# A change to a kernel

A Trainium2 kernel in raw Bass. Each change is traced through the code before it is run; then its result is given, and at the end why.

## The inputs

From the reference program:

~~~python
D_MODEL = 1024
BATCH = 1
SEQ = 256
DEPTH = 1
HEAD_DIM = 64
MIX_WIDTH = D_MODEL
FOX_WIDTH = MIX_WIDTH // 2
SB_WIDTH = MIX_WIDTH - FOX_WIDTH
N_FOX_HEADS = FOX_WIDTH // HEAD_DIM
N_SB_HEADS = SB_WIDTH // HEAD_DIM
IN_PROJ_WIDTH = 3 * FOX_WIDTH + 3 * SB_WIDTH + N_FOX_HEADS
Q_BLOCK = 128
N_MEM = 256
N_XATTN_HEADS = 4
XATTN_HEAD_DIM = D_MODEL // N_XATTN_HEADS
N_GROUPS = 4
EXPERTS_PER_GROUP = 4
N_EXPERTS = N_GROUPS * EXPERTS_PER_GROUP
TOP_K_IN_GROUP = 2
D_FF_EXPERT = D_MODEL // 4
EPS = 1e-6
DEPTH_2 = 2
GRID_W = 64
CTX_LEN = 256
F_GROUPS = 4
F_GROUP_DIM = D_MODEL // 16
F_WIDTH = F_GROUPS * F_GROUP_DIM
M_HEADS = 4
M_HEAD_DIM = 3 * D_MODEL // 32
M_WIDTH = M_HEADS * M_HEAD_DIM
M_CHUNK = 64
K_CONV = 5
A_HEADS = 4
A_NOPE = 64
A_ROPE = 32
A_V = 3 * D_MODEL // 32
A_WIDTH = A_HEADS * A_V
Q_LORA = D_MODEL // 4
KV_LORA = D_MODEL // 8
ROPE_THETA = 10000.0
MLP_HIDDEN = 4 * D_MODEL
MIX_WIDTH_2 = F_WIDTH + M_WIDTH + A_WIDTH
_drawn_inputs = setup_inputs
def setup_inputs(seed=0):
    out = dict(first_inputs(seed))
    for name, value in second_inputs(seed + 1).items():
        if name != "x":
            out[name + "_2"] = value
    return out
def setup_inputs(seed=0):
    import zlib
    import numpy as np
    out = dict(_drawn_inputs(seed))
    spreads = {}
    factors = {'norm_fox_out': 2.827,
     'norm_sb_out': 2.868,
     'norm_xattn': 8.0,
     'norm_mem': 8.0,
     'norm_ffn': 3.016,
     'b_router_group': 64.0,
     'b_router_expert': 6.702,
     'norm_final': 2.692,
     'g_norm1_2': 8.0,
     'g_norm2_2': 4.611,
     'g_mlstm_2': 27.814,
     'g_q_norm_2': 8.0,
     'g_kv_norm_2': 8.0}
    for name, (base, spread) in spreads.items():
        noise = np.random.default_rng([zlib.crc32(name.encode()), seed]).standard_normal(out[name].shape)
        drawn = base * np.exp(spread * noise) if base else spread * noise
        out[name] = __import__('jax').numpy.asarray(drawn.astype(out[name].dtype))
    for name, factor in factors.items():
        out[name] = (out[name] * factor).astype(out[name].dtype)
    return out
~~~

## The kernel

This version passes the check below. Parts that the changes do not touch are left out, as marked.

~~~python
from contextlib import ExitStack
import numpy as np
import concourse.bass as bass
from concourse import mybir
F32 = mybir.dt.float32
F32R = mybir.dt.float32r
ALU = mybir.AluOpType
ACT = mybir.ActivationFunctionType
AX_X = mybir.AxisListType.X
P = 128
D = 1024
KT = D // P
T = 256
TB = T // P
NF = 8
HD = 64
NX = 4
NE = 16
NL = 2
MH = 4
MD = 96
# ... lines 22 to 28 left out
AHEAD = 3
CTX, LAT, ALL = slice(0, T), slice(T, 2 * T), slice(0, 2 * T)
N_QK, N_V, N_XKV, N_SQ = 16, 8, 16, 8
N_MOE = 6 * NE
N_IN2, N_OUT2, N_UPDN = 8 + 4 + 4 + 2 + 1 + 2, 8, 64
# ... lines 34 to 45 left out
MC = MT // 2
# ... lines 47 to 51 left out
for _l in range(NL):
# ... lines 53 to 56 left out
for _name, _n in _COLS:
# ... lines 58 to 63 left out
NORM_LIST = [("mix", 4, 2), ("mem", 4, 2), ("fox", 2, 2), ("sb", 2, 2), ("xattn", 4, 2), ("ffn", 4, 2), ("ctx", 4, 2),
             ("n1_0", 4, 2), ("fin1", 4, 2)]
for _l in range(NL):
# ... lines 67 to 69 left out
    NORM_LIST += [(f"n2_{_l}", 8, 1)]
NORM_LIST += [("fin2", 8, 1)]
LOOPED = ("n1_1", "fin2")
NORM, SQ_AT, ADD_AT, STEPS, HALVES = {}, {}, {}, {}, {}
_sq = _add = 0
# ... lines 75 to 87 stand in the diff
    U_AT[_name] = _at
    _at += _n
_HEAD_STEPS = (6, 7, 8, 9)
V_AT, V_N = {}, {}
_at = 0
for _name, _n in U_STEPS:
    V_AT[_name] = _at
# ... lines 95 to 102 stand in the diff
def normed(name):
    if name in V_N:
        return "u_v", V_AT[name] + V_N[name]
    if name == "fin1":
        return "fin1_tile", KT
    return "norm_out", OUT_NORMS.index(name) + 1
N_UNIT = 2 * NE
UNIT_TURN = 4
N_TURN = 3 * UNIT_TURN
MOE_TURNS = N_UNIT // UNIT_TURN - 1
# ... lines 113 to 128 left out
UNITS = [("fox", h, None) for h in range(NF)] + [("xat", h, None) for h in range(NX)]
for _l in range(NL):
# ... lines 131 to 139 left out
    def add(self, phase, count, engine, counted=True):
# ... lines 141 to 143 left out
    def number(self, phase, j=0):
        return self.first[phase] + j
    def full(self, n):
        return self.counted[: n + 1].count(True)
    def emptied(self, n):
        engine = self.engines[n]
        if engine.startswith("mlstm"):
            return "ml_sum", MH * (int(engine[-1]) + 1)
        return f"job_emptied_{engine}", self.engines[: n + 1].count(engine)
JOBS = Jobs()
# ... lines 154 to 157 left out
for _l in range(NL):
# ... lines 159 to 166 left out
def build(nc, w_stream, mod_stream, c_rows, ml_dram, gate_dram, table_in, small_in, x_in, mem_in, ctx_in, out):
    with ExitStack() as stack:
        sems = {}
        def S(name):
            if name not in sems:
                sems[name] = stack.enter_context(nc.semaphore(name))
            return sems[name]
# ... lines 174 to 184 left out
        res = at("res", [P, KT, 2 * T], take(KT * 2 * T))
        uh_at = take(KT * 2 * T)
        uh = at("uh", [P, KT, 2 * T], uh_at, F32R)
        ul_at = take(KT * 2 * T)
        ul = at("ul", [P, KT, 2 * T], ul_at, F32R)
        uv = at("uv", [P, KT, 2 * T], ul_at)
        sq_at = take(5 * 512)
        sq = at("sq", [P, 5, 512], sq_at)
# ... lines 193 to 199 left out
        rstd = at("rstd", [P, 2 * T], take(2 * T))
        small = at("small", [P, 256], take(256))
        modv = at("modv", [P, 192], take(192))
        gmod = at("gmod", [P, 2 * NL, 16], take(64))
# ... lines 204 to 243 left out
        hh = at("hh", [P, MC, 512], w0, F32R)
        hl = at("hl", [P, MC, 512], w0 + 8192, F32R)
# ... lines 246 to 256 left out
        bank = [pair[i // 2][:, 512 * (i % 2):512 * (i % 2) + 512] for i in range(8)]
# ... lines 258 to 266 left out
        def tab(name, rows=P):
            a, n = COL[name]
            return table[0:rows, a:a + n]
# ... lines 270 to 272 left out
        ident, ones = tab("ident"), tab("ones")
# ... lines 274 to 292 left out
            def link(self, ins):
                ins.then_inc(self.sem, 1)
                self.n += 1
                self.eng.wait_ge(self.sem, self.n if self.more is None else self.more + self.n)
# ... lines 297 to 301 left out
        def full(eng, phase, j=0):
            n = JOBS.number(phase, j)
            eng.wait_ge(S("job_full"), JOBS.full(n))
            return bank[n % 4]
        def emptied(ins, engine):
            ins.then_inc(S(f"job_emptied_{engine}"), 1)
        def wait_emptied(eng, phase, j):
            sem, count = JOBS.emptied(JOBS.number(phase, j))
            eng.wait_ge(S(sem), count)
# ... lines 311 to 441 left out
        def _(act):
            ch = Chain(act, "act_step")
            hi_at = [0]
# ... lines 445 to 449 left out
            def split(to):
                while hi_at[0] <= min(to, N_PIECES - 1):
                    n = hi_at[0]
                    hi_part(n % RING, 16 * (n // RING + 1), n - 3 if n >= RING else None)
                    hi_at[0] += 1
# ... lines 455 to 458 left out
            def square(name, t, src, p, n, after=True):
                if t == 0 and name not in LOOPED:
                    dst = sq[0:p, 3, 0:n]
                else:
                    dst = sq[0:p, t % 2, 0:n]
                    if t >= 3:
                        act.wait_ge(S("norm_add"), ADD_AT[name] + t - 2)
                if len(src.shape) == 3:
                    dst = dst.rearrange("p (a t) -> p a t", a=src.shape[1])
                act.activation(dst, src, ACT.Square).then_inc(S("norm_sq"), 1)
            def root(name, p, n, width, dst=None, eps=None):
                i = NORM[name]
                act.wait_ge(S("norm_ms"), i + 1)
                if i and name not in ("ctx", "n1_0", "fin1"):
                    sem, count = normed(NORM_LIST[i - 1][0])
                    act.wait_ge(S(sem), count)
                dst = rstd[0:p, 0:n] if dst is None else dst
# ... lines 476 to 481 stand in the diff
                for hi, v, bias in parts:
                    if bias is None:
                        last = act.activation(hi, v, ACT.Copy)
                    else:
                        last = act.activation(hi, v, ACT.Identity, bias=bias)
                last.then_inc(S("u_h"), 1)
# ... lines 488 to 648 left out
            def weighted_square(t):
# ... lines 650 to 653 left out
                for j in range(2):
                    last = act.activation(dst[:, j * T:(j + 1) * T], res[:, 2 * t + j, LAT], ACT.Square,
                                          scale=gsum[:, 2 * t + j:2 * t + j + 1])
                last.then_inc(S("norm_sq"), 1)
# ... lines 658 to 669 left out
            def round_mod(l, k2):
                first = l * 48 + (0 if k2 == 0 else 24)
                name = f"n{k2 + 1}_{l}"
                for k in range(KT):
                    parts = []
                    for which, cols in ((0, LAT), (1, CTX)):
                        if which and (k2 == 1 and l == NL - 1 or k2 == 0 and l == 0):
                            continue
                        c = 2 * (first + k) + which
                        parts.append((uh[:, k, cols], uv[:, k, cols], modv[:, c:c + 1]))
                    round_u(name, k, parts)
            for l in range(NL):
# ... lines 682 to 690 stand in the diff
                        for t in range(4):
                            square("fin1", t, res[:, 2 * t:2 * t + 2, LAT], P, 512)
                    if l == 0 and j == 5:
                        root("fin1", P, T, D, sq[:, 2, 0:T])
# ... lines 695 to 801 left out
                def exps(h, kb):
                    t = 4 * (l * MH + h) + kb
                    for d in range(2):
                        if kb >= 2 or l == 0:
                            act.wait_ge(S("ml_arg"), ml_args(l, h, kb, d))
                        else:
                            act.wait_ge(S(f"rb_in{h}_{kb}"), 16 * (l + 1))
# ... lines 809 to 811 left out
                        act.activation(sq[:, 2 * (kb % 2) + d, c], rb(l, h, kb % 2, c)[:, d, :], ACT.Exp,
                                       bias=gcol[:, d, kb, h:h + 1]).then_inc(S("ml_e"), 1)
# ... lines 814 to 823 left out
                        head_squares(h - 1)
                    if kb == 2 and h:
                        head_scale(h - 1)
                head_round(MH - 2)
# ... lines 828 to 843 stand in the diff
                    h0 = (2 * l + half) * MC
                    split(pu + AHEAD - 1)
                    with act.Fori(0, MC // 4) as i:
                        for j in range(4):
                            split_turn(i, 4, pu, j + AHEAD, j + AHEAD)
                            act.wait_ge(S("job_full"), i * 4 + (f0 + j))
# ... lines 850 to 852 left out
                            act.activation(r, bank[(b0 + j) % 4][:, 0:n], ACT.Relu).then_inc(
# ... lines 854 to 857 left out
                            act.activation(hh[:, bass.ds(i * 4 + j, 1), 0:n].rearrange("p a b -> p (a b)"), r,
                                           ACT.Square).then_inc(S("hid_hi"), 1)
                    hi_at[0] = pu + MC + AHEAD
                    pd = pu + MC
                    if half == 0:
                        with act.Fori(0, 4) as i:
# ... lines 864 to 870 stand in the diff
                                act.wait_ge(S("job_emptied_dve"), i * 2 + (b1 + j))
                                act.wait_ge(S("norm_add"), i * 2 + ADD_AT[nxt] + j - 1)
                                c = ALL if l == 0 else LAT
                                src = res[:, bass.ds(i * 2 + j, 1), c] if fixed is None else res[:, 2 * fixed + j, c]
                                if fixed is None:
                                    src = src.rearrange("p a b -> p (a b)")
                                act.activation(sq[:, j, 0:n], src, ACT.Square).then_inc(S("norm_sq"), 1)
# ... lines 878 to 887 stand in the diff
        def _(pe):
            begun = []
            def mm(*operands, **flags):
                ins = pe.matmul(*operands, **flags)
                if begun:
                    begun.clear()
                    ins.then_inc(S("piece_used"), 1)
                return ins
            def claim(phase, j=0):
                n = JOBS.number(phase, j)
                if n >= 4:
                    sem, count = JOBS.emptied(n - 4)
                    pe.wait_ge(S(sem), count)
                return bank[n % 4]
            def parts(n):
                pe.wait_ge(S("w_lo"), n + 1)
                if n:
                    begun.append(n)
            def parts_turn(i, per, n):
                pe.wait_ge(S("w_lo"), i * per + (n + 1))
                begun.append(n)
            def prod(o, n, j, xh, xl, start, stop, m=P, nr=P, **flags):
                h, lo = (w[0:nr, n % RING, j * P:j * P + m] for w in (wh, wl))
                mm(o, h, xh, start=start, stop=False, **flags)
                mm(o, h, xl, start=False, stop=False, **flags)
                return mm(o, lo, xh, start=False, stop=stop, **flags)
# ... lines 914 to 918 left out
            def finish(ins):
                ins.then_inc(S("job_full"), 1)
            def turn_over(count, b):
                for _ in range(count):
                    pe.matmul(bank[b], spin[:, 0:P], spin[:, :], start=True, stop=True)
            def norm(name, p, n):
# ... lines 925 to 927 left out
                if name in LOOPED:
                    pe.wait_ge(S("norm_add"), ADD_AT[name] + steps)
                elif steps > 2:
                    pe.wait_ge(S("norm_add"), ADD_AT[name] + steps - 2)
                else:
                    pe.wait_ge(S("norm_sq"), SQ_AT[name] + steps)
                slots = [3] if name in LOOPED or steps == 1 else [3, (steps - 1) % 2]
                for slot in slots:
                    if slot != 3:
                        pe.wait_ge(S("norm_sq"), SQ_AT[name] + steps)
                    for j in range(HALVES[name]):
                        last = mm(norm_bank(name)[0:p, 0:n], ones[0:p, 0:p], sq[0:p, slot, j * n:(j + 1) * n],
# ... lines 940 to 945 stand in the diff
                    pe.wait_ge(S("w_lo"), n + 3)
                for k in ks:
                    pe.wait_ge(S("u_l"), U_AT[ready] + k + 1)
                    for j, (o, m, cc, begins, signal) in enumerate(outs):
                        if k == KT - 1 and j:
                            begun.append(n + j)
                        last = prod(o, n + j, k, uh[:, k, cc], ul[:, k, cc], k == 0 and begins, k == KT - 1, m=m,
                                    skip_group_check=True)
                        if k == KT - 1 and signal:
                            last.then_inc(S(signal), 1)
            def linear(phase, j, n, cols, first=0, ready=None):
                b = bank[JOBS.number(phase, j) % 4] if first else claim(phase, j)
                for m in range(first, 2):
                    parts(n + m)
                    for k in range(KT):
                        if ready and m == 0:
                            pe.wait_ge(S("u_l"), U_AT[ready] + (k // 2 if ready == "xo" else k) + 1)
# ... lines 963 to 972 left out
            def token_major(phase, j, n, c0):
                b = claim(phase, j)
                for p in range(2):
                    parts(n + p)
                    for tb in range(TB):
                        for k in range(4):
                            t = slice(c0 + tb * P, c0 + (tb + 1) * P)
                            last = prod_t(b[:, tb * T:(tb + 1) * T], n + p, k * T, T, uh[:, 4 * p + k, t],
                                          ul[:, 4 * p + k, t], p + tb + k == 0, p == 1 and k == 3,
                                          skip_group_check=True)
# ... lines 983 to 1179 left out
            for b in y_banks:
                for k in range(2):
                    mm(b[:, k * T:(k + 1) * T], hidl[:, 1, 0:P], uh[:, k, LAT], start=(k == 0), stop=False,
                       skip_group_check=True)
# ... lines 1184 to 1191 left out
            pe.wait_ge(S("norm_rstd"), NORM["ctx"] + 1)
# ... lines 1193 to 1196 left out
            for k in range(UNIT_TURN - 1):
                gate_up(MOE_TURNS, k + 1, S_MOE + 2 + 3 * k)
                down(MOE_TURNS, k, S_MOE + 4 + 3 * k)
            down(MOE_TURNS, UNIT_TURN - 1, S_MOE + N_TURN - 1, final=True)
            for l in range(NL):
# ... lines 1202 to 1209 stand in the diff
                    parts(p)
                    for k in range(KT):
                        last = prod(b[0:width, 0:w], p, k, uh[:, k, cc], ul[:, k, cc], k == 0, k == KT - 1, m=width)
                    finish(last)
                if l == 0:
# ... lines 1215 to 1217 left out
                    pe.wait_ge(S("w_lo"), p0 + 2)
                    def half(ready, cc, j, k):
                        o, m, _ = outs[j]
                        pe.wait_ge(S("u_l"), U_AT[ready] + k + 1)
                        return prod(o[:, cc], p0 - 1 + j, k, uh[:, k, cc], ul[:, k, cc], k == 0, k == KT - 1, m=m,
                                    skip_group_check=True)
# ... lines 1224 to 1232 left out
                    for k in range(KT):
                        for j in range(3):
                            if k == KT - 1 and j:
                                begun.append(p0 - 1 + j)
                            last = half("n1_0", LAT, j, k)
                            if k == KT - 1:
# ... lines 1239 to 1247 stand in the diff
                    tiles_of(f"mqk_{l}", j, p0 + j, MD if j < 7 else P, cols if j < 4 else ALL)
                banks = [claim(f"mv_{l}", j) for j in range(4)]
                for s in range(4):
                    parts(p0 + 8 + s)
# ... lines 1252 to 1372 left out
                def output(b, m, k):
                    if m < 2:
                        pe.wait_ge(S("u_l"), U_AT[f"y_{l}"] + (k + 1 if k < MH else k + 3))
# ... lines 1376 to 1380 left out
                pe.wait_ge(S("w_lo"), s + 2)
# ... lines 1382 to 1384 left out
                    if k == 4:
                        head_turn(MH - 1)
                turn_over(TAIL_SPIN[l], 5)
                for m in range(2):
# ... lines 1389 to 1408 stand in the diff
                            last = prod(b[:, 0:n], pu + 3, k, uh[:, k, cols], ul[:, k, cols], k == 0, k == KT - 1)
                        finish(last)
                    with pe.Fori(1 if half == 0 else 0, MC // 4) as i:
                        for j in range(4):
                            parts_turn(i, 4, pu + j)
                            pe.wait_ge(S("job_emptied_dve"), e_dve - (j == 0))
# ... lines 1415 to 1417 left out
                                            k == 0, k == KT - 1)
                            last.then_inc(S("job_full"), 1)
                    pd = pu + MC
                    b0 = JOBS.number(f"dn{name}_{l}")
# ... lines 1422 to 1428 stand in the diff
                                parts_turn(i, 4, pd + 2 * m + part)
                                for k in range(8):
                                    if part and m == 0 and k in (0, 4, 6, 7):
                                        pe.wait_ge(S("hid_lo"), ready + MC // 2 + {0: 4, 4: 6, 6: 7, 7: 8}[k])
                                    last = prod(bank[(b0 + m) % 4][:, 0:n],
# ... lines 1434 to 1439 stand in the diff
            ch = Chain(dve, "dve_step")
            tt, ts, stt = dve.tensor_tensor, dve.tensor_scalar, dve.scalar_tensor_tensor
            lo_at = [0]
            def lo_part(s, count):
                dve.wait_ge(S("w_hi"), count)
                tt(wl[:, s, :], ring[:, s, :], wh[:, s, :].bitcast(F32), ALU.subtract).then_inc(S("w_lo"), 1)
            def split(to):
                while lo_at[0] <= min(to, N_PIECES - 1):
                    lo_part(lo_at[0] % RING, lo_at[0] + 1)
                    lo_at[0] += 1
# ... lines 1450 to 1452 left out
            def add_square(name, t, p, n):
                if t == STEPS[name] - 1:
                    return
                dve.wait_ge(S("norm_sq"), SQ_AT[name] + t + 1)
                if t > 1:
                    dve.wait_ge(S("norm_add"), ADD_AT[name] + t - 1)
                tt(sq[0:p, 3, 0:n], sq[0:p, 3, 0:n], sq[0:p, t % 2, 0:n], ALU.add).then_inc(S("norm_add"), 1)
# ... lines 1460 to 1462 left out
            def rest(name, i, parts):
                dve.wait_ge(S("u_h"), U_AT[name] + i + 1)
                for lo, v, hi, shift in parts:
                    if shift is None:
                        last = tt(lo, v, hi.bitcast(F32), ALU.subtract)
                    else:
                        last = stt(lo, v, shift, hi.bitcast(F32), ALU.add, ALU.subtract)
                last.then_inc(S("u_l"), 1)
            def norm(name, steps):
# ... lines 1472 to 1757 left out
            dve.tensor_copy(modv[:, 2 * N_MOD - 4:2 * N_MOD], macc[:, 0:4]).then_inc(S("macc_out"), 1)
# ... lines 1759 to 1791 left out
            def mod_bias(l):
                m0 = 32 if l == 0 else 0
                m = modv[:, 2 * N_MOD * l + m0:2 * N_MOD * (l + 1)]
                ch.link(tt(m, m, tab("b_mod")[:, 2 * N_MOD * l + m0:2 * N_MOD * (l + 1)], ALU.add))
                for k2 in range(2 * l == 0, 2):
                    c = 2 * (l * 48 + 8 + 24 * k2)
                    ch.link(stt(gmod[:, 2 * l + k2, :], modv[:, c:c + 16], 1.0, tab(f"g{k2 + 1}_{l}"),
                                ALU.add, ALU.mult))
            def norm_mod(l, k2):
# ... lines 1801 to 1804 left out
                for k in range(KT):
                    vals, lows = [], []
                    for which, cols in ((0, LAT), (1, CTX)):
# ... lines 1808 to 1811 left out
                        else:
                            vals.append((uv[:, k, cols], res[:, k, cols], g[:, 2 * k + which:2 * k + which + 1],
                                         rstd[:, cols.start - off:cols.stop - off]))
                        c = 2 * (first + k) + which
# ... lines 1816 to 1826 stand in the diff
                    dve.wait_ge(S("ml_g_full"), l + 1)
                    ri, rf = slice(32 * d, 32 * d + MH), slice(64 + 32 * d, 64 + 32 * d + MH)
                    ts(rows[d][:, 0, :], bank[4][ri, :], bg[ri, :], None, ALU.add)
                    ts(rows[d][:, 1, :], bank[4][rf, :], bg[rf, :], None, ALU.add).then_inc(S("ml_f"), 1)
# ... lines 1831 to 1983 left out
                def gated(l, m, b, chunk):
                    for which, cc in ((1, CTX), (0, LAT)):
                        if l and which:
                            continue
                        c = 2 * (l * 48 + 8 * chunk + m) + which
# ... lines 1989 to 2004 stand in the diff
                for half, name in enumerate("ab"):
                    pu = p0 + N_IN2 + N_OUT2 + half * 32
                    h0 = (2 * l + half) * MC
                    split(pu + AHEAD - 1)
                    g0 = N_MOD + 24 * half
                    kept = MOE_TURNS + 2 + 8 * half
                    def late_one(i, j):
# ... lines 2012 to 2015 left out
                        if j == 0:
                            dve.wait_ge(S("macc_out"), i + kept)
                        mod_last(1, j % 2, 0, macc[:, j:j + 1]).then_inc(S("mod_used"), 1)
                    def late_one_keep(i):
                        dve.wait_ge(S("mod_used"), i * 4 + (g0 + 4))
                        dve.tensor_copy(modv[:, bass.ds(i * 8 + (2 * N_MOD + 32 + 32 * half), 8)]
                                        .rearrange("p (a b) -> p a b", b=2)[:, :, 0:1],
                                        macc[:, 0:4].rearrange("p (a b) -> p a b", b=1)).then_inc(S("macc_out"), 1)
                    def late_two(i, j):
                        g = g0 + 16 + j
                        dve.wait_ge(S(f"mod_in{j}"), i * 16 + 16 * (g // 2 + 1))
                        dve.wait_ge(S("mod_used"), i * 2 + g)
                        if j == 0:
                            dve.wait_ge(S("macc_out"), i + (kept + 4))
                        dot(1, j, 1, macc[:, 2 * j + 1:2 * j + 2], pair[2][:, :])
                        mod_last(1, j, 0, macc[:, 2 * j:2 * j + 1]).then_inc(S("mod_used"), 1)
                    def late_two_keep(i):
                        dve.wait_ge(S("mod_used"), i * 2 + (g0 + 18))
                        dve.tensor_copy(modv[:, bass.ds(i * 4 + (2 * N_MOD + 16 * half), 4)],
                                        macc[:, 0:4]).then_inc(S("macc_out"), 1)
# ... lines 2036 to 2048 left out
                    pd = pu + MC
                    nxt = ("n1_1" if l == 0 else "fin2") if half else None
                    b0, f0 = JOBS.number(f"dn{name}_{l}"), JOBS.full(JOBS.number(f"dn{name}_{l}"))
                    if nxt:
                        dve.wait_ge(S("hid_lo"), 2 + MC * (2 * l + half + 1))
                        ch.link(dve.memset(sq[:, 3, :], 0.0))
                    ends = nxt and l == NL - 1
                    def down_turn(i, fixed=None):
                        for j in range(2):
                            dve.wait_ge(S("job_full"), i * 2 + (f0 + j))
# ... lines 2059 to 2071 left out
                            last.then_inc(S("job_emptied_dve"), 1)
                            if l == 0:
                                late_two(i, j)
                        if l == 0:
                            late_two_keep(i)
                        if nxt:
                            for j in range(2):
# ... lines 2079 to 2085 stand in the diff
                    if ends:
# ... lines 2087 to 2096 stand in the diff
                stt(res[:, j, LAT], res[:, j, LAT], g[:, j:j + 1], rstd[:, 0:T], ALU.mult,
                    ALU.mult).then_inc(S("fin2_tile"), 1)
def pack(inputs):
    f = {k: np.asarray(v) for k, v in inputs.items()}
    def fm(w, c0, c1, width=P, at=0):
# ... lines 2102 to 2107 left out
    def moving(w, c0, c1, k, width):
        out = []
        for c in range(c0, c1, width):
            for g in range(KT // k):
                t = np.zeros((P, PIECE), np.float32)
                part = w[g * k * P:(g + 1) * k * P, c:c + width].reshape(k, P, width).transpose(1, 0, 2)
# ... lines 2114 to 2147 left out
        for half in range(2):
# ... lines 2149 to 2179 left out
        for half in range(2):
# ... lines 2181 to 2207 left out
        for k2 in (1, 2):
# ... lines 2209 to 2239 left out
~~~

## The check

Each version is built for the chip and then run in the instruction-level simulator with its race detector on. The run must end, and the outputs must be finite and agree with the reference within bounds. A version can fail by a data race, a semaphore race, a deadlock, NaN or inf, wrong values, a read of memory that it has not written, or a refusal by the build. The simulator fills memory that was never written with NaN and refuses most reads of bytes that still belong to an earlier tile. The race detector takes semaphore waits and drains, with what follows from them, as order. Queue order serves between TensorE's matmuls and transposes, except in the row-tile case below; on another engine it does not order a compute instruction's write after an earlier compute instruction's read, whatever the distance. It also counts as data races, when nothing orders them, two engines on one PSUM bank and 32-partition quadrant, reads included; two matmuls from different row tiles of one tiling mode into one bank and quadrant; and two Pool instructions in which different Q7 cores both read or both write the same 16 partitions, the cores being counted from each operand's start partition. A wait on an engine's compute instruction covers its earlier compute instructions. Most reads of SBUF or PSUM bytes last written under another tensor's name are refused, padding included.

## Change 1, to the kernel above

~~~diff
--- before.py
+++ after.py
@@ -75,13 +75,18 @@
 for _i, (_name, _steps, _halves) in enumerate(NORM_LIST):
     NORM[_name], STEPS[_name], HALVES[_name] = _i, _steps, _halves
     SQ_AT[_name], ADD_AT[_name] = _sq, _add
-    _sq += _steps
-    _add += _steps if _name in LOOPED else max(_steps - 2, 0)
+    _sq += {"n2_0": 10, "n1_1": 9}.get(_name, _steps)
+    _add += {"n2_0": 5, "n1_1": 6}.get(_name, _steps if _name in LOOPED else max(_steps - 2, 0))
 U_STEPS = [("mix", 8), ("mem", 8), ("fox", 4), ("sb", 4), ("xattn", 8), ("xo", 4), ("ffn", 8)]
 for _l in range(NL):
     if _l == 0:
         U_STEPS += [("c1_0", 8)]
-    U_STEPS += [(f"n1_{_l}", 8), (f"y_{_l}", 10), (f"n2_{_l}", 8)]
+    else:
+        U_STEPS += [("n1_1c", 8)]
+    U_STEPS += [(f"n1_{_l}", 8), (f"y_{_l}", 10)]
+    if _l == 0:
+        U_STEPS += [("n2_0c", 8)]
+    U_STEPS += [(f"n2_{_l}", 8)]
 U_AT = {}
 _at = 0
 for _name, _n in U_STEPS:
@@ -95,8 +100,9 @@
     V_N[_name] = 0 if _name == "xo" else len(_HEAD_STEPS) if _name.startswith("y_") else _n
     _at += V_N[_name]
 SPIN = {"mix": (0, 19, 6), "sb": (0, 6, 6), "xattn": (6, 8, 6), "ffn": (6, 8, 6),
-        "n2_0": (7, 17, 5), "n1_1": (18, 17, 6), "n2_1": (5, 8, 5)}
+        "n2_1": (5, 8, 5)}
 TAIL_SPIN = (6, 8)
+HALVED = ("n2_0", "n1_1")
 OUT_NORMS = [_name for _name, _, _ in NORM_LIST if _name not in V_N and _name not in ("fin1", "ctx")]
 def value_count(name, step):
     return V_AT[name] + (_HEAD_STEPS.index(step) if name.startswith("y_") else step) + 1
@@ -476,6 +482,21 @@
                 ch.link(act.activation(dst, norm_bank(name)[0:p, 0:n], ACT.Ln,
                                        bias=tab("eps")[0:p] if eps is None else eps, scale=1.0 / width))
                 act.activation(dst, dst, ACT.Exp, scale=-0.5).then_inc(S("norm_rstd"), 1)
+            def root_half(name, c):
+                if c is CTX:
+                    act.wait_ge(S("half_ms"), HALVED.index(name) + 1)
+                else:
+                    act.wait_ge(S("norm_ms"), NORM[name] + 1)
+                sem, count = normed(NORM_LIST[NORM[name] - 1][0])
+                act.wait_ge(S(sem), count)
+                ch.link(act.activation(rstd[:, c], bank[7][:, c], ACT.Ln, bias=tab("eps"), scale=1.0 / D))
+                last = act.activation(rstd[:, c], rstd[:, c], ACT.Exp, scale=-0.5)
+                last.then_inc(S("half_rstd" if c is CTX else "norm_rstd"), 1)
+            def round_half(l, k2, cols, k):
+                which = 1 if cols is CTX else 0
+                c = 2 * (l * 48 + 24 * k2 + k) + which
+                name = f"n{k2 + 1}_{l}" + ("c" if which else "")
+                round_u(name, k, [(uh[:, k, cols], uv[:, k, cols], modv[:, c:c + 1])])
             def round_u(name, i, parts, ready=None):
                 sem, count = ready or ("u_v", value_count(name, i))
                 act.wait_ge(S(sem), count)
@@ -682,9 +703,8 @@
                 cols = lin_cols(l)
                 n = cols.stop - cols.start
                 p0 = S_L + l * LAYER_PIECES + 1
-                if l:
-                    root(f"n1_{l}", P, 2 * T, D)
-                round_mod(l, 0)
+                if l == 0:
+                    round_mod(l, 0)
                 for j in range(8):
                     split(p0 + j + AHEAD)
                     if l == 0 and j == 1:
@@ -828,16 +848,46 @@
                 head_squares(MH - 1)
                 head_scale(MH - 1)
                 head_round(MH - 1)
-                lag = l
-                for m in range(KT + lag):
-                    if m < KT:
-                        split(p0 + N_IN2 + min(m, KT - 2) + AHEAD)
-                    if m >= lag:
-                        wait_emptied(act, f"out_{l}", m - lag)
-                        square(f"n2_{l}", m - lag, res[:, m - lag, cols], P, n)
-                split(p0 + N_IN2 + KT - 1 + AHEAD)
-                root(f"n2_{l}", P, n, D)
-                round_mod(l, 1)
+                po = p0 + N_IN2
+                if l == 0:
+                    for m in range(KT - 2):
+                        split(po + m + AHEAD)
+                        wait_emptied(act, "out_0", m)
+                        square("n2_0", m, res[:, m, ALL], P, 512)
+                    split(po + KT + 1)
+                    def last_square(m, c):
+                        if c is LAT:
+                            wait_emptied(act, "out_0", m)
+                        else:
+                            act.wait_ge(S("out_added"), m - 5)
+                            act.wait_ge(S("norm_add"), ADD_AT["n2_0"] + m - 2)
+                        act.activation(sq[:, m % 2, c], res[:, m, c], ACT.Square).then_inc(S("norm_sq"), 1)
+                    last_square(KT - 2, CTX)
+                    last_square(KT - 1, CTX)
+                    root_half("n2_0", CTX)
+                    last_square(KT - 2, LAT)
+                    round_half(0, 1, CTX, 0)
+                    round_half(0, 1, CTX, 1)
+                    split(po + KT + 2)
+                    last_square(KT - 1, LAT)
+                    for k in range(2, 4):
+                        round_half(0, 1, CTX, k)
+                    root_half("n2_0", LAT)
+                    for k in range(4, KT):
+                        round_half(0, 1, CTX, k)
+                    for k in range(KT):
+                        round_half(0, 1, LAT, k)
+                else:
+                    lag = 1
+                    for m in range(KT + lag):
+                        if m < KT:
+                            split(po + min(m, KT - 2) + AHEAD)
+                        if m >= lag:
+                            wait_emptied(act, "out_1", m - lag)
+                            square("n2_1", m - lag, res[:, m - lag, cols], P, n)
+                    split(po + KT - 1 + AHEAD)
+                    root("n2_1", P, n, D)
+                    round_mod(l, 1)
                 for half, name in enumerate("ab"):
                     pu = p0 + N_IN2 + N_OUT2 + half * 32
                     b0, f0 = JOBS.number(f"up{name}_{l}"), JOBS.full(JOBS.number(f"up{name}_{l}"))
@@ -864,7 +914,7 @@
                             split_turn(i, 4, pd, AHEAD, AHEAD + 3)
                     else:
                         nxt = "n1_1" if l == 0 else "fin2"
-                        turns = 4 if l < NL - 1 else 3
+                        turns = 3
                         b1 = JOBS.emptied(JOBS.number(f"dnb_{l}"))[1]
                         def down_squares(i, fixed=None):
                             for j in range(2):
@@ -878,10 +928,32 @@
                         with act.Fori(0, turns) as i:
                             split_turn(i, 4, pd, AHEAD, AHEAD + 3)
                             down_squares(i)
-                        if turns == 3:
-                            hi_at[0] = pd + 12 + AHEAD
+                        hi_at[0] = pd + 12 + AHEAD
+                        if l:
                             split(pd + 15)
                             down_squares(3, 3)
+                        else:
+                            split(pd + 16)
+                            act.wait_ge(S("job_emptied_dve"), b1 + 6)
+                            act.wait_ge(S("norm_add"), ADD_AT["n1_1"] + 5)
+                            act.activation(sq[:, 0, :], res[:, 6, ALL], ACT.Square).then_inc(S("norm_sq"), 1)
+                            split(pd + 17)
+                            act.wait_ge(S("down_added"), 1)
+                            act.wait_ge(S("norm_add"), ADD_AT["n1_1"] + 6)
+                            act.activation(sq[:, 1, CTX], res[:, 7, CTX], ACT.Square).then_inc(S("norm_sq"), 1)
+                            root_half("n1_1", CTX)
+                            round_half(1, 0, CTX, 0)
+                            round_half(1, 0, CTX, 1)
+                            split(pd + 18)
+                            act.wait_ge(S("job_emptied_dve"), b1 + 7)
+                            act.activation(sq[:, 1, LAT], res[:, 7, LAT], ACT.Square).then_inc(S("norm_sq"), 1)
+                            for k in range(2, 4):
+                                round_half(1, 0, CTX, k)
+                            root_half("n1_1", LAT)
+                            for k in range(4, KT):
+                                round_half(1, 0, CTX, k)
+                            for k in range(KT):
+                                round_half(1, 0, LAT, k)
                     hi_at[0] = pd + MC + AHEAD
             root("fin2", P, T, D)
         @block.tensor
@@ -940,6 +1012,13 @@
                                   start=(slot == 3 and j == 0), stop=(slot == slots[-1] and j == HALVES[name] - 1))
                 last.then_inc(S("norm_ms"), 1)
                 turn_over(after, spare)
+            def half_sum(name, c, squares):
+                pe.wait_ge(S("norm_add"), ADD_AT[name] + (5 if name == "n2_0" else 6))
+                pe.wait_ge(S("norm_sq"), SQ_AT[name] + squares)
+                for k, slot in enumerate((3, 0, 1)):
+                    last = mm(bank[7][:, c], ones, sq[:, slot, c], start=(c is CTX and k == 0), stop=(k == 2),
+                              skip_group_check=True)
+                last.then_inc(S("half_ms" if c is CTX else "norm_ms"), 1)
             def together(ready, n, outs, ks=range(KT)):
                 if ks[0] == 0:
                     parts(n)
@@ -1202,8 +1281,6 @@
                 cols = lin_cols(l)
                 n = cols.stop - cols.start
                 p0 = S_L + l * LAYER_PIECES + 1
-                if l:
-                    norm(f"n1_{l}", P, 2 * T)
                 def tiles_of(phase, j, p, width, cc):
                     b = claim(phase, j)
                     w = cc.stop - cc.start
@@ -1239,9 +1316,28 @@
                                 last.then_inc(S(outs[j][2]), 1)
                 else:
                     b = [claim(f"mqk_{l}", j) for j in range(2)]
-                    together(f"n1_{l}", p0 - 1, [(bank[4][:, :], P, ALL, True, "ml_g_full"),
-                                                 (b[0][0:MD, 0:n], MD, cols, True, "job_full"),
-                                                 (b[1][0:MD, 0:n], MD, cols, True, "job_full")])
+                    parts(p0 - 1)
+                    for k in range(KT):
+                        pe.wait_ge(S("u_l"), U_AT["n1_1c"] + k + 1)
+                        prod(bank[4][:, CTX], p0 - 1, k, uh[:, k, CTX], ul[:, k, CTX], k == 0, k == KT - 1,
+                             skip_group_check=True)
+                        if k == 3:
+                            half_sum("n1_1", LAT, 9)
+                    turn_over(8, 5)
+                    pe.wait_ge(S("w_lo"), p0 + 2)
+                    for k in range(KT):
+                        pe.wait_ge(S("u_l"), U_AT["n1_1"] + k + 1)
+                        last = prod(bank[4][:, LAT], p0 - 1, k, uh[:, k, LAT], ul[:, k, LAT], False, k == KT - 1,
+                                    skip_group_check=True)
+                        if k == KT - 1:
+                            last.then_inc(S("ml_g_full"), 1)
+                        for j in range(2):
+                            if k == KT - 1:
+                                begun.append(p0 + j)
+                            last = prod(b[j][0:MD, 0:n], p0 + j, k, uh[:, k, LAT], ul[:, k, LAT], k == 0, k == KT - 1,
+                                        m=MD, skip_group_check=True)
+                            if k == KT - 1:
+                                finish(last)
                 for j in range(2, 8):
                     if l == 0 and j == 4:
                         norm("fin1", P, T)
@@ -1389,20 +1485,60 @@
                     if m:
                         begun.append(s + m)
                     finish(output(early[m], m, KT - 1))
-                for m in range(2, KT):
+                for m in range(2, KT - (2 if l == 0 else 0)):
                     b = claim(f"out_{l}", m)
                     parts(s + m)
                     for k in range(KT):
                         last = output(b, m, k)
                     finish(last)
-                norm(f"n2_{l}", P, n)
+                if l == 0:
+                    b = {m: claim("out_0", m) for m in (6, 7)}
+                    for c in (CTX, LAT):
+                        for m in (6, 7):
+                            if c is CTX and m == 7:
+                                pe.wait_ge(S("w_lo"), s + m + 1)
+                            elif (c is CTX) == (m == 6):
+                                parts(s + m)
+                            for k in range(KT):
+                                last = prod((b[m] if c is CTX else bank[m - 2])[:, c], s + m, k, uh[:, k, c],
+                                            ul[:, k, c], k == 0, k == KT - 1)
+                            last.then_inc(S("out_ctx" if c is CTX else "job_full"), 1)
+                            if c is LAT and m == 6:
+                                half_sum("n2_0", CTX, 8)
+                else:
+                    norm(f"n2_{l}", P, n)
                 for half, name in enumerate("ab"):
                     pu = p0 + N_IN2 + N_OUT2 + half * 32
                     b0 = JOBS.number(f"up{name}_{l}")
                     e_dve, e_act = JOBS.emptied(b0 - 1)[1], JOBS.emptied(b0)[1]
-                    if half == 0:
+                    if half == 0 and l == 0:
+                        b = [claim("upa_0", j) for j in range(3)]
+                        def up(j, k, c):
+                            ready = "n2_0c" if c is CTX else "n2_0"
+                            pe.wait_ge(S("u_l"), U_AT[ready] + k + 1)
+                            return prod(b[j][:, c], pu + j, k, uh[:, k, c], ul[:, k, c], c is CTX and k == 0,
+                                        k == KT - 1, skip_group_check=True)
+                        parts(pu)
+                        pe.wait_ge(S("w_lo"), pu + 2)
+                        for k in range(KT):
+                            for j in range(2):
+                                up(j, k, CTX)
+                            if k == 2:
+                                half_sum("n2_0", LAT, 10)
+                        pe.wait_ge(S("w_lo"), pu + 3)
+                        for k in range(KT):
+                            up(2, k, CTX)
+                        for k in range(KT):
+                            for j in range(3):
+                                if k == KT - 1 and j:
+                                    begun.append(pu + j)
+                                last = up(j, k, LAT)
+                                if k == KT - 1:
+                                    finish(last)
+                    elif half == 0:
                         together(f"n2_{l}", pu, [(claim(f"upa_{l}", j)[:, 0:n], P, cols, True, "job_full")
                                                  for j in range(3)])
+                    if half == 0:
                         b = claim(f"upa_{l}", 3)
                         parts(pu + 3)
                         for k in range(KT):
@@ -1422,7 +1558,8 @@
                     e_dve, e_act = JOBS.emptied(b0)[1], JOBS.emptied(b0 - 1)[1]
                     ready = 2 + MC * (2 * l + half)
                     pe.wait_ge(S("hid_lo"), ready + MC // 2)
-                    with pe.Fori(0, 4) as i:
+                    halved = l == 0 and half
+                    with pe.Fori(0, 3 if halved else 4) as i:
                         for m in range(2):
                             pe.wait_ge(S("job_emptied_dve"), i * 2 + (e_dve - 2 + m))
                             for part in range(2):
@@ -1434,6 +1571,23 @@
                                                 pd + 2 * m + part, k, hh[:, part * 8 + k, 0:n],
                                                 hl[:, part * 8 + k, 0:n], part + k == 0, part == 1 and k == 7)
                             last.then_inc(S("job_full"), 1)
+                    if halved:
+                        for m in range(2):
+                            pe.wait_ge(S("job_emptied_dve"), 6 + (e_dve - 2 + m))
+                            for c in (CTX, LAT) if m else (ALL,):
+                                b = bank[6 if c is LAT else (b0 + m) % 4]
+                                for part in range(2):
+                                    n_piece = pd + 12 + 2 * m + part
+                                    if c is CTX and part:
+                                        pe.wait_ge(S("w_lo"), n_piece + 1)
+                                    elif not (c is LAT and part == 0):
+                                        parts(n_piece)
+                                    for k in range(8):
+                                        last = prod(b[:, c], n_piece, k, hh[:, part * 8 + k, c], hl[:, part * 8 + k, c],
+                                                    part + k == 0, part == 1 and k == 7)
+                                    if c is LAT and part == 0:
+                                        half_sum("n1_1", CTX, 8)
+                                last.then_inc(S("down_ctx" if c is CTX else "job_full"), 1)
             norm("fin2", P, T)
         @block.vector
         def _(dve):
@@ -1816,11 +1970,46 @@
                         lows.append((ul[:, k, cols], uv[:, k, cols], uh[:, k, cols], modv[:, c:c + 1]))
                     steps.append((vals, lows))
                 norm(f"n{k2 + 1}_{l}", steps)
+            def half_tile(l, k2, cols, k):
+                which = 1 if cols is CTX else 0
+                name = f"n{k2 + 1}_{l}"
+                if which:
+                    dve.wait_ge(S("half_rstd"), HALVED.index(name) + 1)
+                else:
+                    dve.wait_ge(S("norm_rstd"), NORM[name] + 1)
+                stt(uv[:, k, cols], res[:, k, cols], gmod[:, 2 * l + k2, 2 * k + which:2 * k + which + 1], rstd[:, cols],
+                    ALU.mult, ALU.mult).then_inc(S("u_v"), 1)
+            def half_rest(l, k2, cols, k):
+                which = 1 if cols is CTX else 0
+                c = 2 * (l * 48 + 24 * k2 + k) + which
+                name = f"n{k2 + 1}_{l}" + ("c" if which else "")
+                rest(name, k, [(ul[:, k, cols], uv[:, k, cols], uh[:, k, cols], modv[:, c:c + 1])])
+            def half_tiles(l, k2, add_last, then):
+                half_tile(l, k2, CTX, 0)
+                half_tile(l, k2, CTX, 1)
+                half_rest(l, k2, CTX, 0)
+                half_tile(l, k2, CTX, 2)
+                half_rest(l, k2, CTX, 1)
+                add_last()
+                half_tile(l, k2, CTX, 3)
+                half_rest(l, k2, CTX, 2)
+                then()
+                for k in range(4, KT):
+                    half_tile(l, k2, CTX, k)
+                    half_rest(l, k2, CTX, k - 1)
+                for k in range(KT):
+                    half_tile(l, k2, LAT, k)
+                    if k == 0:
+                        half_rest(l, k2, CTX, KT - 1)
+                    else:
+                        half_rest(l, k2, LAT, k - 1)
+                half_rest(l, k2, LAT, KT - 1)
             for l in range(NL):
                 cols = lin_cols(l)
                 n = cols.stop - cols.start
                 p0 = S_L + l * LAYER_PIECES + 1
-                norm_mod(l, 0)
+                if l == 0:
+                    norm_mod(l, 0)
                 split(p0 + 3)
                 bg = tab(f"b_g_{l}")
                 def gate_bias(d):
@@ -1989,16 +2178,40 @@
                         src = b[:, cc] if l == 0 else b[:, 0:T]
                         last = stt(res[:, m, cc], src, modv[:, c:c + 1], res[:, m, cc], ALU.mult, ALU.add)
                     return last
-                for m in range(KT):
-                    split(p0 + N_IN2 + min(m, KT - 2) + AHEAD)
-                    b = full(dve, f"out_{l}", m)
-                    emptied(gated(l, m, b, 2), "dve")
-                    if m >= 2 + l:
-                        add_square(f"n2_{l}", m - 1 - l, P, n)
-                for m in range(KT - 1 - l, KT):
-                    add_square(f"n2_{l}", m, P, n)
-                split(p0 + N_IN2 + KT - 1 + AHEAD)
-                norm_mod(l, 1)
+                def add_half(m, b, c, chunk):
+                    w = 2 * (8 * chunk + m) + (1 if c is CTX else 0)
+                    return stt(res[:, m, c], b[:, c], modv[:, w:w + 1], res[:, m, c], ALU.mult, ALU.add)
+                po = p0 + N_IN2
+                if l == 0:
+                    for m in range(KT - 2):
+                        split(po + m + AHEAD)
+                        b = full(dve, "out_0", m)
+                        emptied(gated(0, m, b, 2), "dve")
+                        if m >= 2:
+                            add_square("n2_0", m - 1, P, 512)
+                    split(po + KT + 1)
+                    add_square("n2_0", KT - 3, P, 512)
+                    out_bank = {m: bank[JOBS.number("out_0", m) % 4] for m in (6, 7)}
+                    for m in (6, 7):
+                        dve.wait_ge(S("out_ctx"), m - 5)
+                        add_half(m, out_bank[m], CTX, 2).then_inc(S("out_added"), 1)
+                    full(dve, "out_0", 6)
+                    emptied(add_half(6, bank[4], LAT, 2), "dve")
+                    def add_last():
+                        full(dve, "out_0", 7)
+                        emptied(add_half(7, bank[5], LAT, 2), "dve")
+                    half_tiles(0, 1, add_last, lambda: split(po + KT + 2))
+                else:
+                    for m in range(KT):
+                        split(po + min(m, KT - 2) + AHEAD)
+                        b = full(dve, f"out_{l}", m)
+                        emptied(gated(l, m, b, 2), "dve")
+                        if m >= 2 + l:
+                            add_square(f"n2_{l}", m - 1 - l, P, n)
+                    for m in range(KT - 1 - l, KT):
+                        add_square(f"n2_{l}", m, P, n)
+                    split(po + KT - 1 + AHEAD)
+                    norm_mod(l, 1)
                 if l == 0:
                     for j in range(2):
                         dve.memset(small[:, 94 + j:95 + j], 0.0).then_inc(S("hid_lo"), 1)
@@ -2079,7 +2292,7 @@
                                 dve.wait_ge(S("norm_sq"), i * 2 + (SQ_AT[nxt] + j + 1))
                                 dve.wait_ge(S("norm_add"), i * 2 + (ADD_AT[nxt] + j))
                                 tt(sq[:, 3, 0:n], sq[:, 3, 0:n], sq[:, j, 0:n], ALU.add).then_inc(S("norm_add"), 1)
-                    turns = 3 if ends else 4
+                    turns = 3 if nxt else 4
                     with dve.Fori(0, turns) as i:
                         split_turn(i, 4, pd, AHEAD, AHEAD + 3)
                         down_turn(i)
@@ -2087,10 +2300,26 @@
                         lo_at[0] = pd + 12 + AHEAD
                         split(pd + 15)
                         down_turn(3, 3)
+                    elif nxt:
+                        lo_at[0] = pd + 12 + AHEAD
+                        split(pd + 16)
+                        late_two(3, 0)
+                        late_two(3, 1)
+                        late_two_keep(3)
+                        dve.wait_ge(S("macc_out"), MOE_TURNS + 2 + 16)
+                        mod_bias(1)
+                        dve.wait_ge(S("job_full"), f0 + 6)
+                        last_bank = [bank[(b0 + j) % 4] for j in range(2)]
+                        add_half(6, last_bank[0], CTX, 5)
+                        add_half(6, last_bank[0], LAT, 5).then_inc(S("job_emptied_dve"), 1)
+                        split(pd + 17)
+                        dve.wait_ge(S("down_ctx"), 1)
+                        add_half(7, last_bank[1], CTX, 5).then_inc(S("down_added"), 1)
+                        def add_down():
+                            dve.wait_ge(S("job_full"), f0 + 7)
+                            add_half(7, bank[6], LAT, 5).then_inc(S("job_emptied_dve"), 1)
+                        half_tiles(1, 0, add_down, lambda: split(pd + 18))
                     lo_at[0] = pd + MC + AHEAD
-                if l == 0:
-                    dve.wait_ge(S("macc_out"), MOE_TURNS + 2 + 16)
-                    mod_bias(1)
             dve.wait_ge(S("norm_rstd"), NORM["fin2"] + 1)
             g = tab("g_fin2")
             for j in range(KT):
~~~

### Trace

1. Hunks in order.
- Counts: `n2_0` takes 10 `norm_sq` and 5 `norm_add`; `n1_1` takes 9 and 6. `U_STEPS` gains `n1_1c` and `n2_0c`; two `SPIN` entries go and `HALVED` comes.
- ACT: `root_half` (bank 7, `rstd`, `half_ms`, `half_rstd`), `round_half`; layer 1 loses its opening root and round; out and down tails are split by columns.
- PE: `half_sum` into bank 7; out tiles 6 and 7 use job banks for CTX and banks 4, 5 for LAT; up tiles 0..2 go by halves; down tile 7 uses its job bank for CTX and bank 6 for LAT; the layer 1 gate goes by halves in bank 4.
- DVE: `half_tiles`, `add_half`, semaphores `out_added`, `down_added`; `mod_bias(1)` and `late_two(3, ...)` move ahead of the last down tiles.

2. Square and add counts, `n2_0`. ACT squares tiles 0..5 (6), then 6C, 7C (8), 6L, 7L (10). DVE adds t=1..4 in the loop and t=5 after it, 5 in all. Slot 3 then holds tiles 0..5, slot 0 tile 6, slot 1 tile 7. Is a slot overwritten early? Tile 6 needs add 4 and waits `ADD_AT + m - 2`, which is +4; tile 7 waits +5. The LAT halves follow on ACT behind those waits.

3. Same for `n1_1`. Three turns give 6 squares and 6 adds; tile 6 makes 7, 7C makes 8, 7L makes 9. `half_sum` asks 8, then 9, and add +6. Tile 6 waits +5 (tile 4's add), tile 7 waits +6. These agree with the loop's formula at i=3.

4. PSUM bits in bank 7. CTX starts with `start=(c is CTX and k == 0)`, clearing the bank's bits. LAT has no start: its columns are clear, so the first matmul overwrites and the next two add. That is the Trainium skill's rule in "PSUM — Partial Sum Buffer". The same form holds in the up banks (`c is CTX and k == 0`) and bank 4 in layer 1 (False for LAT). Separate engines on bank 7? ACT reads CTX in `root_half`; PE returns for LAT only after `norm_sq` 10 or 9, whose last square is queued behind that read.

5. Other banks. Out 6C sits in a job bank read by DVE after `out_ctx`; PE next writes job bank 7, then banks 4 and 5, never the bank being read. Claims for `upa_0` 0..2 wait for outs 4, 5, 6 to be emptied. Down 7C is read by DVE while PE writes bank 6. Does DVE's `late_two(3, ...)` touch bank 6? Its `dot` writes `pair[2]`, banks 4 and 5; `mod_last`'s scratch is left out, so that part cannot be read. The old `SPIN` for `n1_1` named bank 6 just after the down jobs, which is consistent with it being free, though not proof. Bank 4 in layer 1 follows a `u_l` wait, and that increment covers DVE's scratch writes. `turn_over(8, 5)` also lies behind it.

6. Piece ring at out. `hi_part` gets n-3, so piece n needs `piece_used` n-3. `split(po+9)` needs po+6: `parts(s + 6)` in 6C supplies it. 7C only waits `w_lo`; 6L uses s+6 again; 7L calls `parts(s + 7)`, whose first matmul completes after the last use of s+6. `split(po+10)` needs po+7, given by 7L. PE's `pu + 2` is count po+10, reached by `split(po+9)`; `pu + 3` is reached by `then`.

7. Cycle at `n2_0`? PE: 6C, 7C, 6L, CTX sum, 7L. The CTX sum needs 7C's square, which needs `out_added` 2, which needs only `out_ctx` 2. DVE needs 6L before CTX tile 0, and PE issues 6L before the sum. ACT rounds CTX 0, 1, splits, then needs out 7 emptied; DVE's `add_last` comes after rest 1 and needs rounds 0, 1 only. PE sums LAT after k=2, needing rest 2; ACT's round 2 precedes its LAT root. DVE's rest 4 needs round 4 after that root, which PE can already release. No cycle.

8. Down tail pieces. Three turns leave both counters at pd+15. `split(pd+16)` needs `piece_used` pd+13 (tile 6, part 1). `split(pd+17)` needs pd+14, `parts` of 7C. `split(pd+18)` needs pd+15, from 7L part 1, after the last use of pd+14. 7C part 1 waits `w_lo` pd+16, already given. The end value `pd + MC + AHEAD`, pd+19, equals the real position.

9. Cycle at `n1_1`? ACT splits pd+16, then waits b1+6; DVE splits, runs mod work, adds tile 6. `late_two(3, 0)` waits `macc_out` 3+kept+4, one short of the 18th; its keep makes `MOE_TURNS + 18`, which `mod_bias` waits. 7C gives `down_ctx`, `down_added`, square 8, PE's sum after 7L part 0. DVE's `add_down` waits only for `f0 + 7`. PE's LAT sum sits at k=3 and needs rest 3, whose round 3 precedes ACT's LAT root. `w_lo` `p0 + 2` is pd+19, if p0-1 is pd+16, given by `then`. It moves.

10. `uv` shares bytes with `ul`. Could CTX tile k overwrite what PE still reads? `half_rstd` follows `half_ms`, which follows 6C and 7C; LAT tiles follow `norm_ms`, which follows 7L. `uh` is held by the same waits. Each `ul` tile is rewritten by its rest before PE's `u_l` wait.

11. DVE reading its own `res`. The skill's "VectorE: DVE Perf Modes" says DRAIN does not secure a same-engine read after write. Here `out_added`, ACT's square, `norm_sq`, PE, `half_ms`, `half_rstd` return to DVE before the CTX reads; `job_emptied_dve` starts the LAT chain. `gmod` is linked in `mod_bias`. `rstd` reuse at `n1_1` waits for all `n2_0` values, `V_AT + 8`, which now counts both halves.

12. Order of `u_v`, `u_h`, `u_l`: CTX 0..7, then LAT 0..7 on both engines; the last CTX rest comes before LAT rest 0. The list order matches. `half_rstd` reaches 1 and 2; `norm_rstd` rises once per norm. Gate columns `2 * (8 * chunk + m) + which` equal the old formula at l=0.

13. Layer 1 opening. `mqk_1` claims wait only for tile 4 and 5 counts, while down tiles 6 and 7C used those two banks. PE writes them after `u_l` of `n1_1`, after DVE emptied all. `begun` receives p0 and p0+1 as before; `ml_g_full` and two `finish` calls keep their totals.

14. Weighing. No fault was found. The riskiest new access is 7L in bank 6 beside DVE's mod work, closed only as far as `pair[2]` in the printed `dot` line; next is the CTX overwrite of `ul`, closed by the `half_rstd` wait in `half_tile`. The hidden operand form of `output` is a smaller doubt. A pass is forecast.

Verdict before the run: it passes the check (chance of passing: 82 in 100).

### Result

The version passed the check.

## Why change 1 passed

A near version failed with a data race:

~~~text
PsumBankConflict: PSUM bank conflict (core 0): PE WRITE(pair0) and the earlier DVE READ(pair0) both use PSUM bank 0, partitions 0-31, and nothing orders them: the earlier instruction is DVE instruction #1051 and engine PE is only synchronized with DVE instructions through #1041.
[cut]
~~~

From that version to this one (the hunks that bear on the fault; one other is left out):

~~~diff
--- before.py
+++ after.py
@@ -1501,6 +1501,6 @@
                                 parts(s + m)
                             for k in range(KT):
-                                last = prod(b[m][:, c], s + m, k, uh[:, k, c], ul[:, k, c], c is CTX and k == 0,
-                                            k == KT - 1, skip_group_check=True)
+                                last = prod((b[m] if c is CTX else bank[m - 2])[:, c], s + m, k, uh[:, k, c],
+                                            ul[:, k, c], k == 0, k == KT - 1)
                             last.then_inc(S("out_ctx" if c is CTX else "job_full"), 1)
                             if c is LAT and m == 6:
@@ -1575,6 +1575,6 @@
                         for m in range(2):
                             pe.wait_ge(S("job_emptied_dve"), 6 + (e_dve - 2 + m))
-                            b = bank[(b0 + m) % 4]
                             for c in (CTX, LAT) if m else (ALL,):
+                                b = bank[6 if c is LAT else (b0 + m) % 4]
                                 for part in range(2):
                                     n_piece = pd + 12 + 2 * m + part
@@ -1585,6 +1585,5 @@
                                     for k in range(8):
                                         last = prod(b[:, c], n_piece, k, hh[:, part * 8 + k, c], hl[:, part * 8 + k, c],
-                                                    c is not LAT and part + k == 0, part == 1 and k == 7,
-                                                    skip_group_check=True)
+                                                    part + k == 0, part == 1 and k == 7)
                                     if c is LAT and part == 0:
                                         half_sum("n1_1", CTX, 8)
@@ -2198,8 +2197,8 @@
                         add_half(m, out_bank[m], CTX, 2).then_inc(S("out_added"), 1)
                     full(dve, "out_0", 6)
-                    emptied(add_half(6, out_bank[6], LAT, 2), "dve")
+                    emptied(add_half(6, bank[4], LAT, 2), "dve")
                     def add_last():
                         full(dve, "out_0", 7)
-                        emptied(add_half(7, out_bank[7], LAT, 2), "dve")
+                        emptied(add_half(7, bank[5], LAT, 2), "dve")
                     half_tiles(0, 1, add_last, lambda: split(po + KT + 2))
                 else:
@@ -2319,5 +2318,5 @@
                         def add_down():
                             dve.wait_ge(S("job_full"), f0 + 7)
-                            add_half(7, last_bank[1], LAT, 5).then_inc(S("job_emptied_dve"), 1)
+                            add_half(7, bank[6], LAT, 5).then_inc(S("job_emptied_dve"), 1)
                         half_tiles(1, 0, add_down, lambda: split(pd + 18))
                     lo_at[0] = pd + MC + AHEAD
~~~

The easiest break is a PSUM bank read by DVE while PE fills its other half. After `out_ctx`, DVE runs `add_half(m, out_bank[m], CTX, 2)` on a job bank while PE goes on to the LAT halves. The operand `(b[m] if c is CTX else bank[m - 2])[:, c]` sends those to banks 4 and 5. In the down tail, `b = bank[6 if c is LAT else (b0 + m) % 4]` keeps PE off the bank DVE reads after `down_ctx`. DVE reads the moved halves from `bank[4]`, `bank[5]` and `bank[6]` after `job_full`.

The near version wrote both halves into one bank, `b[m][:, c]` for out and `bank[(b0 + m) % 4]` for down. Nothing made PE wait for DVE's CTX read before out half 6L or before part 0 of down half 7L. Out half 7L was ordered already: it follows `half_sum("n2_0", CTX, 8)`, whose eighth square waits for `out_added` 2. Its message reports that shape: a PE write and an earlier DVE read in bank 0, partitions 0-31, with PE synchronized only through DVE #1041 and the read at #1051. It does not name the tile; an out or down half is likely. Disjoint columns do not help: the check counts bank and 32-partition quadrant, and the Trainium skill's PSUM page says disjoint columns still collide. With banks of their own, the LAT products can also use `k == 0` or `part + k == 0` as start without clearing bits beside a finished CTX half.

The trace in hindsight. The forecast was right. Step 5 decided it: PE goes to banks 4, 5 and 6, "never the bank being read". Step 4 covers the one bank still shared by halves between PE and ACT, bank 7, by the queue order of ACT's squares behind its CTX read. Step 5 rested partly on left-out lines, the scratch of `mod_last`, and inferred that bank 6 was free from the old `SPIN`. Step 9 assumed that piece `p0 - 1` is `pd + 16`. The pass settles in the simulator the doubts over bank 6 and the operands in `output`; a chip was not run.

To carry over. When a product is split by columns so that another engine can read the first half early, check that the second half goes to a different PSUM bank or waits for that read. Disjoint columns of one bank and quadrant still conflict.
